# A change to a kernel

A Trainium2 kernel in raw Bass. Each change is traced through the code before it is run; then its result is given, and at the end why.

## The inputs

From the reference program:

~~~python
D_MODEL = 1024
BATCH = 1
SEQ = 256
DEPTH = 2
CHUNK = 64
Q_BLOCK = 128
EPS = 1e-6
N_A_LAYERS = DEPTH // 2
N_B_LAYERS = DEPTH - N_A_LAYERS
A_HEADS = 6
A_HEAD_DIM = 128
A_WIDTH = A_HEADS * A_HEAD_DIM
CONV_K = 4
B_HEADS = 6
QK_NOPE = 128
QK_ROPE = 64
V_HEAD = 128
Q_LORA = 256
KV_LORA = 256
B_WIDTH = B_HEADS * V_HEAD
ROPE_THETA = 10000.0
N_MEM = 256
MEM_HEADS = 4
MEM_HEAD_DIM = 64
MEM_WIDTH = MEM_HEADS * MEM_HEAD_DIM
D_FF = 2816
MIX_WIDTH = A_WIDTH + MEM_WIDTH
A_IN = 4 * A_WIDTH + 2 * A_HEADS + MEM_WIDTH
B_IN = Q_LORA + MEM_WIDTH
DEPTH_2 = 1
SSM_EXPAND = 2
SSM_D_INNER = SSM_EXPAND * D_MODEL
SSM_HEAD_DIM = 64
SSM_HEADS = SSM_D_INNER // SSM_HEAD_DIM
SSM_GROUPS = 8
SSM_HEADS_PER_GROUP = SSM_HEADS // SSM_GROUPS
SSM_STATE = 128
SSM_CONV = 4
SSM_CHUNK = 128
SSM_CONV_DIM = SSM_D_INNER + 2 * SSM_GROUPS * SSM_STATE
ATT_HEADS = 8
ATT_HEAD_DIM = 128
ATT_WIDTH = ATT_HEADS * ATT_HEAD_DIM
MOBA_BLOCK = 256
MOBA_TOPK = 3
N_BRANCHES = 2
LN_EPS = 1e-5
def setup_inputs(seed=0):
    out = dict(first_inputs(seed))
    for name, value in second_inputs(seed + 1).items():
        if name != "x":
            out[name + "_2"] = value
    for name, value in third_inputs(seed + 2).items():
        if name != "x":
            out[name + "_3"] = value
    return out
def setup_inputs(seed=0):
    import zlib
    import numpy as np
    out = dict(_drawn_inputs(seed))
    spreads = {}
    factors = {'mem_norm': 7.171,
     'b_q_norm': 6.995,
     'kv_in_norm': 4.39,
     'kv_lat_norm': 4.418,
     'ffn_norm_3': 6.903,
     'mix_norm_3': 22.776,
     'b_scale_3': 3.243}
    for name, (base, spread) in spreads.items():
        noise = np.random.default_rng([zlib.crc32(name.encode()), seed]).standard_normal(out[name].shape)
        drawn = base * np.exp(spread * noise) if base else spread * noise
        out[name] = __import__('jax').numpy.asarray(drawn.astype(out[name].dtype))
    for name, factor in factors.items():
        out[name] = (out[name] * factor).astype(out[name].dtype)
    return out
~~~

## The kernel

This version passes the check below. Parts that the changes do not touch are left out, as marked.

~~~python
from contextlib import ExitStack, contextmanager
import numpy as np
import concourse.bass as bass
from concourse import mybir
F32 = mybir.dt.float32
F32R = mybir.dt.float32r
I32 = mybir.dt.int32
ALU = mybir.AluOpType
ACT = mybir.ActivationFunctionType
AX_X = mybir.AxisListType.X
P = 128
D = 1024
# ... lines 13 to 20 left out
LEAD = 3
# ... lines 22 to 24 left out
NH = 6
DK = 128
MEM = 256
MH, MD = 4, 64
ROPE = 64
LAT = 256
GRP = 8
HPG = 4
SH = GRP * HPG
# ... lines 34 to 79 left out
    def up(self, by=1):
        self.sent += by
        return self.sem, by
class Core:
    def __init__(self, nc, ctx, A):
        self.nc, self.ctx, self.A = nc, ctx, A
# ... lines 86 to 95 left out
        self.acc = ctx.enter_context(nc.psum_tensor("acc", [P, 4, 512], F32))
# ... lines 97 to 100 left out
        self.params = self.sb("params", [P, 4 * P])
        self.head_rows = self.sb("ssm_rows", [P, 3, SH])
        self.landed = [self.lasting(f"weights_landed_{s}") for s in range(SLOTS)]
        self.rounded = ctx.enter_context(nc.semaphore("weights_rounded"))
        self.split = ctx.enter_context(nc.semaphore("weights_split"))
# ... lines 106 to 109 left out
        self.turned, self.fed_hi, self.fed = (self.lasting("input_" + s) for s in ("turned", "rounded", "split"))
# ... lines 111 to 126 left out
    def c(self, name):
        a, b = CONSTS[name]
        return self.const[:, a:b]
    def count_of(self, name):
        if name not in self.semaphores:
            self.semaphores[name] = Count(self.ctx.enter_context(self.nc.semaphore(name)))
        return self.semaphores[name]
# ... lines 134 to 152 left out
    def rows(self, w, r0, kc):
# ... lines 154 to 159 left out
        _, kc, cols, _ = self.items[n]
        return self.raw[:, n % SLOTS, 0:kc * cols]
    def item(self, n):
        _, kc, cols, _ = self.items[n]
        return [w[:, n % SLOTS, 0:kc * cols].rearrange("p (k n) -> p k n", k=kc) for w in (self.wh, self.wl)]
    def load_weights(self, sp, upto=None):
        while self.issued < min(len(self.items), self.taken + SLOTS if upto is None else upto):
# ... lines 167 to 171 left out
            for cols, src in parts:
                sp.dma_start(self.raw_item(n).rearrange("p (k n) -> p k n", k=kc)[:, :, cols], src).then_inc(*landed.up(16))
            self.landing.append(landed.sent)
            self.issued += 1
    def round_weights(self, act, upto):
        upto = min(upto, self.taken + LEAD)
        while self.n_rounded < min(len(self.items), upto):
            n = self.n_rounded
            _, kc, cols, gain = self.items[n]
            raw, hi = self.raw_item(n), self.item(n)[0]
            act.wait_ge(self.landed[n % SLOTS].sem, self.landing[n])
            if gain is None:
                last = self.nc.scalar.activation(self.wh[:, n % SLOTS, 0:kc * cols], raw, ACT.Copy)
            else:
                g = self.g[gain[0]]
                for k in range(kc):
                    last = self.nc.scalar.activation(hi[:, k, :], raw[:, k * cols:(k + 1) * cols], ACT.Copy,
                                                     scale=g[:, gain[1] + k:gain[1] + k + 1])
            last.then_inc(self.rounded, 1)
            self.n_rounded += 1
# ... lines 192 to 211 left out
    def project(self, pe, n, out, pair, before=None):
# ... lines 213 to 287 left out
    def last_rows(self, pe, n, pairs, tail, before):
# ... lines 289 to 299 left out
        if tail.early:
            tail.feed.turn(pe, 0)
        before(5)
        self.quarter(pe, n, pairs[0], order[3], False, False).then_inc(self.used, 1)
        if tail.early:
            tail.feed.turn(pe, 1)
# ... lines 306 to 323 left out
class Feed:
    def __init__(self, K, src, order, gain=None, norm=False, row=False):
        self.K, self.src, self.order, self.gain, self.norm, self.row = K, src, order, gain, norm, row
        self.turns_left = 4
    def begin(self, ready, late=False):
        K = self.K
        self.late = late
        self.ready = ready
        self.n, K.feeds = K.feeds, K.feeds + 1
# ... lines 333 to 339 left out
    def turn(self, pe, i):
        K = self.K
        t, half = self.order[i]
        pe.wait_ge(*self.ready(i))
        if i >= 2:
            pe.wait_ge(*K.fed(4 * self.n + i - 1))
        for c in range(4):
            at = half * 512 + c * P
            last = K.nc.tensor.transpose(self.bank(i)[:, c * P:(c + 1) * P], self.src[:, t, at:at + P], K.c("ident"))
        last.then_inc(*K.turned.up())
        self.turns_left -= 1
    def round_quarter(self, act, i):
        K, nc = self.K, self.K.nc
        t, half = self.order[i]
        act.wait_ge(*K.turned(4 * self.n + i + 1))
# ... lines 355 to 365 left out
        K, nc = self.K, self.K.nc
# ... lines 367 to 379 left out
    def square_rows(self, act):
        K, nc = self.K, self.K.nc
        if self.norm:
            for t in range(NT):
# ... lines 384 to 386 left out
                nc.scalar.activation(junk, self.src[:, t, :], ACT.Square, accum_out=K.root[:, t:t + 1])\
# ... lines 388 to 391 left out
    def invert_root(self, dve):
        K, nc = self.K, self.K.nc
# ... lines 394 to 398 left out
        if self.row:
            nc.vector.tensor_tensor(K.diag[:, :, :], K.c("ident").unsqueeze(1).to_broadcast([P, NT, P]),
# ... lines 401 to 407 left out
        K = self.K
# ... lines 409 to 412 left out
        K = self.K
# ... lines 414 to 421 left out
    def before_chunk(self, pe, k):
        if k == 0:
            while self.turns_left > (0 if self.late else 1):
                self.turn(pe, 4 - self.turns_left)
        if k == 2 and self.turns_left:
            self.turn(pe, 3)
# ... lines 428 to 430 left out
    def scalar_part(self, act):
        pass
    def vector_part(self, dve):
        pass
class FeedTail:
    early = True
    def __init__(self, K, feed):
        self.K, self.feed, self.order = K, feed, feed.order
    def begin(self):
        K = self.K
# ... lines 441 to 443 left out
    def reserve(self, e):
        pass
    def sync_part(self, sp):
        pass
    def scalar_part(self, act):
        K, feed = self.K, self.feed
# ... lines 450 to 457 left out
        K, feed = self.K, self.feed
# ... lines 459 to 469 left out
class NormTail:
    early = False
    order = BY_TOKENS
    def __init__(self, K, feed, gain, bias=None, first_tokens=False):
        self.K, self.feed, self.rows = K, feed, [v for v in (gain, bias) if v is not None]
# ... lines 475 to 478 left out
        K = self.K
# ... lines 480 to 484 left out
    def sync_part(self, sp):
        K = self.K
# ... lines 487 to 489 left out
        for i, row in enumerate(self.rows):
# ... lines 491 to 493 left out
        K, nc, feed = self.K, self.K.nc, self.feed
# ... lines 495 to 506 left out
    def vector_part(self, dve, last_item, alpha, scale_of):
        K, nc, feed = self.K, self.K.nc, self.feed
# ... lines 509 to 513 left out
        def norm(t):
# ... lines 515 to 523 left out
            if t == 0:
                dve.wait_ge(*K.rows_loaded(self.loaded_at + 16 * len(self.rows)))
# ... lines 526 to 558 left out
class Input:
    def __init__(self, K, src, chunks=DC, pair=None):
        self.K, self.src, self.chunks = K, src, chunks
        self.hi, self.lo = pair or (K.hi, K.lo)
        self.before = 0
        self.rounded, self.split = K.count_of("source_rounded"), K.count_of("source_split")
    def round_chunk(self, act, c):
        if c == 0:
            self.before = self.rounded.sent
        self.K.nc.scalar.activation(self.hi[:, c % DC, :], self.src[:, c, :], ACT.Copy).then_inc(*self.rounded.up())
    def split_chunk(self, dve, c):
        dve.wait_ge(*self.rounded(self.before + c + 1))
        self.K.nc.vector.tensor_tensor(self.lo[:, c % DC, :], self.src[:, c, :], self.hi[:, c % DC, :].bitcast(F32),
# ... lines 572 to 580 left out
    def sum_row(self, pe):
        pass
    def copy_row(self, act):
        pass
    def await_row(self, dve):
        pass
def plan_ffn(K, gate, up, g0, u0, down, gain, between=None):
    for s in range(NF):
# ... lines 589 to 592 left out
        if s:
            K.rows(down, (s - 1) * FSTEP, 2)
    K.rows(down, (NF - 1) * FSTEP, 2)
def plan_rows(K, w):
    for r in range(0, w.shape[0], 2 * P):
        K.rows(w, r, 2)
def plan_columns(K, w, c0, n, gain=None):
    for c in range(c0, c0 + n, FSTEP):
        K.columns(w, c, min(FSTEP, c0 + n - c), w.shape[0] // P, gain)
# ... lines 602 to 615 stand in the diff
        groups.append((names, v.rearrange("n (c p) -> (n c) p", p=P)))
    K.g, pieces, at = {}, [], 0
    for names, v in groups:
        n = v.shape[0]
        for i, name in enumerate(names):
            K.g[name] = K.params[:, at + i * n // len(names):at + (i + 1) * n // len(names)]
        done = 0
        while done < n:
            k = min(n - done, P - (at + done) % P)
            pieces.append(((at + done) // P, (at + done) % P, k, v[done:done + k, :]))
# ... lines 626 to 637 stand in the diff
            for t in range(NT):
                sp.dma_start(K.x[:, t, :], A["x"][0, t * P:(t + 1) * P, :]).then_inc(*x_loaded[t].up(16))
            K.load_weights(sp)
            sp.dma_start(K.const[:, split_at:], A["consts"][:, split_at:]).then_inc(*K.constants_loaded.up(16))
            for i, row in enumerate((A["a_log_2"], A["dt_bias_2"], A["d_skip_2"])):
                sp.dma_start(K.head_rows[:, i, :], row.rearrange("(a h) -> a h", a=1).to_broadcast([P, SH]))\
                    .then_inc(*K.constants_loaded.up(16))
# ... lines 645 to 652 stand in the diff
            K.round_weights(act, 2)
            feed.square_rows(act)
# ... lines 655 to 673 stand in the diff
            K.split_weights(dve, LEAD)
def rms_norm(K, src, dst, gain, chunks=DC, squares=None):
    nc = K.nc
    squared, summed, rooted, inverse, normed = (K.count_of("norm_" + s) for s in
                                                ("squared", "summed", "rooted", "inverse", "normed"))
    sq = K.h if squares is None else squares
    with ExitStack() as e, K.stage() as (block, _):
# ... lines 681 to 685 left out
        def _(act):
            for c in range(0, chunks, 2):
                nc.scalar.activation(sq[:, c:c + 2, :], src[:, c:c + 2, :], ACT.Square).then_inc(*squared.up())
# ... lines 689 to 698 left out
        def _(dve):
# ... lines 700 to 702 left out
            for c in range(chunks):
                nc.vector.scalar_tensor_tensor(out=dst[:, c, :], in0=src[:, c, :], scalar=gain[:, c:c + 1],
                                               in1=wide_root[:, 1, :], op0=ALU.mult, op1=ALU.mult).then_inc(*normed.up())
def ffn(K, feed, tail, alpha=1.0, join=True, keys=None, gain_row=None):
    nc, norm = K.nc, feed.norm
    gated, gscaled, silued, hidden, hrounded, hsplit = (K.count_of(s) for s in (
# ... lines 709 to 711 left out
    with ExitStack() as e:
# ... lines 713 to 716 left out
        if gain_row is not None:
            grow = e.enter_context(K.fresh("residual_gain", [P, D], F32))
            gain_loaded, renormed = K.count_of("inputs_loaded"), K.count_of("norm_normed")
        with K.stage(3 * NF + early + late, join=join) as (block, n0):
# ... lines 721 to 736 left out
            def _(pe):
# ... lines 738 to 753 left out
                for s in range(NF):
                    before = feed.before_chunk if s == 0 else None
                    K.arrived(pe, a_item(s))
                    if s >= 2:
                        pe.wait_ge(*(gscaled if norm else silued)(s - 1))
# ... lines 759 to 784 left out
            def _(act):
                feed.copy_row(act)
                for s in range(NF):
# ... lines 788 to 799 left out
                    nc.scalar.activation(sg[:, s % 2, :, :], gr[:, s % 2, :, :] if norm else two(gate_bank(s)), ACT.Silu)\
                        .then_inc(*silued.up())
# ... lines 802 to 822 left out
            def _(dve):
                for s in range(NF):
# ... lines 825 to 830 left out
                    if norm:
                        dve.wait_ge(*gated(s + 1))
                        if s >= 2:
                            dve.wait_ge(*silued(s - 1))
# ... lines 835 to 838 left out
                    dve.wait_ge(*silued(s + 1))
# ... lines 840 to 867 left out
def project_out(K, src, chunks, tail, alpha=1.0, inp=None):
    nc, passed = K.nc, inp
    inp = inp or Input(K, src, chunks=chunks)
    items = chunks // 2
    with ExitStack() as e, K.stage(items, join=passed is not None) as (block, n0):
# ... lines 873 to 916 left out
def project_features(K, src, chunks, dst, pair=None):
    nc = K.nc
    added = K.count_of("output_added")
    inp = Input(K, src, chunks=chunks, pair=pair)
# ... lines 921 to 956 left out
    with K.stage(join=True) as (block, _):
# ... lines 958 to 963 left out
def attend(K, heads, terms, v_of, out_of, scale, mask=None, width=P):
    nc = K.nc
    scored, scaled, maxed, negated, exped, inverse, normed, turned, turned_copied, mixed, copied = (
        K.count_of("attention_" + s) for s in ("scored", "scaled", "maxed", "negated", "exped", "inverse",
                                             "normed", "turned", "turned_copied", "mixed", "copied"))
    with ExitStack() as e:
# ... lines 970 to 973 left out
        rows = lambda h: slice(64 * (h % 2), 64 * (h % 2) + 64) if width == 64 else slice(0, P)
        with K.stage() as (block, _):
# ... lines 976 to 979 left out
            def _(pe):
# ... lines 981 to 991 left out
                for h in range(heads + 1):
                    if h + 2 < heads:
                        scores(h + 2)
                    if h < heads:
# ... lines 996 to 998 left out
                        for t in range(NT):
                            for kt in range(NT):
                                last = nc.tensor.transpose(K.work[:, 2 + h % 2, kt * T + t * P:kt * T + (t + 1) * P],
                                                           p_[:, h % 2, t, kt * P:(kt + 1) * P], K.c("ident"))
                        last.then_inc(*turned.up())
                    if h >= 1:
                        g = h - 1
                        pe.wait_ge(*turned_copied(g + 1))
                        if g >= 2:
                            pe.wait_ge(*copied(g - 1))
                        for kt in range(NT):
                            last = nc.tensor.matmul(K.acc[rows(g), g % 2, 0:T], v_of(g, kt), pT[:, g % 2, kt, :],
# ... lines 1011 to 1013 left out
            def _(dve):
                for h in range(heads + 3):
# ... lines 1016 to 1040 left out
                    if h >= 3:
                        g = h - 3
                        dve.wait_ge(*mixed(g + 1))
                        nc.vector.tensor_copy(out_of(g), K.acc[rows(g), g % 2, 0:T]).then_inc(*copied.up())
            @block.scalar
            def _(act):
                for h in range(heads + 1):
                    if h < heads:
                        act.wait_ge(*negated(h + 1))
                        if h >= 2:
                            act.wait_ge(*turned(h - 1))
# ... lines 1052 to 1055 left out
                    if h >= 1:
                        g = h - 1
                        act.wait_ge(*turned(g + 1))
# ... lines 1059 to 1062 left out
def group_norm(K, src, groups, per, scale_width, floor, combine, scratch, squares):
# ... lines 1064 to 1066 left out
    pairs, columns = groups // 2, groups * NT
    with ExitStack() as e:
        sq, diag = squares, scratch
        col = e.enter_context(K.fresh("norm_columns", [P, 2, columns], F32))
        bank = lambda g: K.work[:, g % 4, :].rearrange("p (a t) -> p a t", a=2)
        steps = len(combine(0, bank(0)))
        with K.stage() as (block, _):
# ... lines 1074 to 1077 left out
            def _(act):
                for g in range(pairs):
                    if g >= 2:
                        act.wait_ge(*summed(g - 1))
                    nc.scalar.activation(sq[:, g % 2, :, :], src[:, 2 * g * per:2 * (g + 1) * per, :], ACT.Square)\
                        .then_inc(*squared.up())
                act.wait_ge(*averaged(1))
                nc.scalar.activation(col[:, 0, :], col[:, 0, :], ACT.Sqrt).then_inc(*rooted.up())
# ... lines 1086 to 1103 left out
            def _(dve):
                def make_diagonals(g):
                    if g >= 2:
                        dve.wait_ge(*rowed(g - 1))
                    nc.vector.tensor_tensor(
                        diag[:, g % 2, :, :], K.c("ident").unsqueeze(1).to_broadcast([P, 2 * NT, P]),
                        col[:, 1, 2 * NT * g:2 * NT * (g + 1)].unsqueeze(2).to_broadcast([P, 2 * NT, P]), ALU.mult)\
                        .then_inc(*spread.up())
                dve.wait_ge(*summed(pairs))
                nc.vector.scalar_tensor_tensor(out=col[:, 0, :], in0=K.acc[:, 0, 0:columns], scalar=1.0 / scale_width, in1=floor,
                                               op0=ALU.mult, op1=ALU.add).then_inc(*averaged.up())
                dve.wait_ge(*rooted(1))
                nc.vector.reciprocal(col[:, 1, :], col[:, 0, :]).then_inc(*inverse.up())
# ... lines 1117 to 1125 left out
def delta_mixer(K, feed):
    nc, A = K.nc, K.A
    N = NH * NT
    with ExitStack() as e:
# ... lines 1130 to 1154 left out
        def row(col):
            return col.unsqueeze(2).to_broadcast([P, N, P])
# ... lines 1157 to 1160 left out
        zeroed, first_tap, tap, silued = (K.count_of("conv_" + s) for s in ("zeroed", "raw_ready", "tap_added", "silued"))
        loaded, emptied = K.count_of("inputs_loaded"), K.count_of("projection_scaled")
# ... lines 1163 to 1168 left out
        turned, copied = K.count_of("transposed"), K.count_of("copied")
        prod = products
        with K.stage(11, join=True) as (block, n0):
            bank = lambda i: K.work[:, i % 3, :]
            two = lambda b: b.rearrange("p (m t) -> p m t", m=2)
            rstd = lambda rows, m: K.rstd[0:rows, 0:T].unsqueeze(1).to_broadcast([rows, m, T])
# ... lines 1175 to 1179 left out
            def _(pe):
# ... lines 1181 to 1192 left out
                def turn(j):
                    if j:
                        pe.wait_ge(*copied(j))
                    src = qkv[:, NH:2 * NH, :] if j < 3 else qkv[:, 2 * NH:3 * NH, :]
                    for i in range(4):
                        hh, t = 2 * (j % 3) + i // 2, i % 2
                        last = nc.tensor.transpose(K.acc[:, 3, i * P:(i + 1) * P], src[:, hh, t * P:(t + 1) * P], K.c("ident"))
                    last.then_inc(*turned.up())
# ... lines 1201 to 1215 left out
                for t in range(NT):
                    last = nc.tensor.transpose(K.work[:, 3, 2 * NH * t:2 * NH * (t + 1)], baT[:, 0, t * P:(t + 1) * P],
                                               K.c("ident")[0:2 * NH, 0:2 * NH])
# ... lines 1219 to 1222 left out
                pe.wait_ge(*inputs(1))
                sum_lengths(0)
                item(5)
                sum_lengths(1)
# ... lines 1227 to 1233 stand in the diff
                pe.wait_ge(*spread(1))
# ... lines 1235 to 1245 stand in the diff
                sum_lengths(4)
                item(9)
                sum_lengths(5)
                item(10)
                pe.wait_ge(*masked_once(1))
                pe.wait_ge(*spread(2))
                spread_rows(K.c("ident"))
                pe.wait_ge(*silued(9))
                turn(3)
                pe.wait_ge(*emptied(11))
                multiply(K.work, qT)
                turn(4)
                turn(5)
            @block.scalar
            def _(act):
                def weigh_first_tap(c):
                    if c >= 2:
                        act.wait_ge(*silued(c - 1))
                    act.wait_ge(*emptied(c + 2))
                    for m in range(2):
                        last = nc.scalar.activation(total[:, c % 2, m, :], pad[:, c % 2, m, 0:T], ACT.Copy,
                                                    scale=taps[0][:, chunk(c) + m:chunk(c) + m + 1])
                    last.then_inc(*first_tap.up())
                def silu(c):
                    act.wait_ge(*tap(6 * (c + 1)))
                    nc.scalar.activation(qkv[:, chunk(c):chunk(c) + 2, :], total[:, c % 2, :, :], ACT.Silu).then_inc(*silued.up())
                    if c < 6:
                        act.wait_ge(*silued(c + 1))
# ... lines 1274 to 1276 left out
                def take(j):
                    act.wait_ge(*turned(j + 1))
                    if j < 3:
                        nc.scalar.activation(ktok[:, 4 * j:4 * j + 4, :].rearrange("p n d -> p (n d)"), K.acc[:, 3, :], ACT.Copy)\
                            .then_inc(*copied.up())
                    else:
                        for i in range(4):
                            n = 4 * (j - 3) + i
                            last = nc.scalar.activation(vtok[:, n, :], K.acc[:, 3, i * P:(i + 1) * P], ACT.Copy, scale=beta[:, n:n + 1])
                        last.then_inc(*copied.up())
                act.dma_start(al[:, 0, :], A["a_A_log"][0:1, :].to_broadcast([P, NH])).then_inc(*loaded.up(16))
                act.dma_start(al[:, 1, :], A["a_dt_bias"][0:1, :].to_broadcast([P, NH])).then_inc(*loaded.up(16))
                K.round_weights(act, n0 + LEAD)
# ... lines 1290 to 1300 stand in the diff
                    if c == 1:
                        act.wait_ge(*inputs(1))
                        nc.scalar.activation(h_t(beta), ba[:, :, 0:NH].rearrange("p t h -> p h t"), ACT.Exp, scale=-1.0)
                        nc.scalar.activation(al[:, 0, :], al[:, 0, :], ACT.Exp)
                        nc.scalar.activation(e_, e_, ACT.Exp).then_inc(*exped.up())
# ... lines 1306 to 1438 left out
        with K.stage() as (block, _):
# ... lines 1440 to 1443 left out
            def _(pe):
                def multiply_first(q):
# ... lines 1446 to 1452 left out
                    for j in range(4):
                        n = 4 * (q % G) + j
                        last = nc.tensor.matmul(first_bank(q)[:, j * P:(j + 1) * P], CT[:, n, :],
                                                K.c("ident") if q < G else X[:, n, :], start=True, stop=True)
# ... lines 1457 to 1472 left out
            def _(dve):
# ... lines 1474 to 1476 left out
                ident = K.c("ident").unsqueeze(1).to_broadcast([P, 4, P])
# ... lines 1478 to 1480 left out
                for q in range(STEPS):
                    r = parts(q)
                    if q < G:
                        dve.wait_ge(*first(q + 1))
                        nc.vector.tensor_tensor(X[:, r, :], ident, four(first_bank(q)), ALU.subtract).then_inc(*updated.up())
                        nc.vector.tensor_tensor(XT[:, r, :], ident, CT[:, r, :], ALU.subtract).then_inc(*updated.up())
# ... lines 1487 to 1537 left out
        with K.stage(3) as (block, n0):
# ... lines 1539 to 1553 left out
            def six(bank0, hh, rows=slice(0, P)):
                return K.work[rows, bank0 + hh // 4, (hh % 4) * P:(hh % 4 + 1) * P]
            def flat(bank0, rows=slice(0, P)):
                return K.work[rows, bank0:bank0 + 2, :].rearrange("p b i -> p (b i)")[:, 0:NH * P]\
# ... lines 1558 to 1634 left out
class MemoryKeys:
    early, late = 0, 4
    def __init__(self, K, e):
        self.K = K
        sb = lambda name, shape, dt=F32: e.enter_context(K.fresh(name, shape, dt))
        self.mem, self.col = sb("mem_tokens", [P, NT, D]), sb("mem_columns", [P, 3, NT])
        self.hi, self.lo = sb("mem_hi", [P, DC, T], F32R), sb("mem_lo", [P, DC, T], F32R)
        self.loaded, self.passed, self.turned = (K.count_of(s) for s in ("inputs_loaded", "projection_passed_on", "transposed"))
# ... lines 1643 to 1654 stand in the diff
            for c in range(4):
                at = half * 512 + c * P
                last = K.nc.tensor.transpose(K.acc[:, j, c * P:(c + 1) * P], self.mem[:, t, at:at + P], K.c("ident"))
            last.then_inc(*self.turned.up())
    def expand(self, pe, n):
        K, nc = self.K, self.K.nc
# ... lines 1661 to 1674 left out
    def prepare(self, act):
        K, nc, col = self.K, self.K.nc, self.col
        act.wait_ge(*self.loaded(16))
        for t in range(NT):
            nc.scalar.activation(self.lo[:, 4 * t:4 * t + 4, :].rearrange("p c i -> p (c i)"), self.mem[:, t, :], ACT.Square,
                                 accum_out=col[:, 0, t:t + 1]).then_inc(*self.squared.up())
        act.wait_ge(*self.squared(NT))
# ... lines 1682 to 1688 stand in the diff
        for t in range(NT):
            nc.vector.tensor_scalar(self.mem[:, t, :], self.mem[:, t, :], col[:, 2, t:t + 1], None, ALU.mult)\
                .then_inc(*self.normed.up())
    def square(self, act):
# ... lines 1693 to 1701 stand in the diff
                                              scale=K.g["mem_norm"][:, at:at + 1])
# ... lines 1703 to 1708 stand in the diff
            for c in range(4):
                at = 4 * half + c
                last = K.nc.vector.scalar_tensor_tensor(
                    out=self.lo[:, at, t * P:(t + 1) * P], in0=K.acc[:, j, c * P:(c + 1) * P],
# ... lines 1713 to 1716 left out
        K, nc = self.K, self.K.nc
# ... lines 1718 to 1722 left out
    def sines(self, act):
        pass
    def angles(self, dve):
        pass
    def tables(self, dve):
        pass
class LatentKeys:
# ... lines 1730 to 1733 left out
    def __init__(self, K, e):
        self.K = K
        sb = lambda name, shape, dt=F32: e.enter_context(K.fresh(name, shape, dt))
        K.k_nope, K.k_rope = sb("k_nope", [P, NH, T]), sb("k_rope", [ROPE, 1, T])
        K.v_mla = sb("v_mla", [P, NT, NH * P])
        K.cos, K.sin = sb("cos", [ROPE, T]), sb("sin", [ROPE, T])
# ... lines 1740 to 1742 left out
        self.loaded, self.scaled, self.passed = (K.count_of(s) for s in (
            "inputs_loaded", "projection_scaled", "projection_passed_on"))
# ... lines 1745 to 1751 left out
        K = self.K
# ... lines 1753 to 1755 left out
        K = self.K
# ... lines 1757 to 1761 left out
        K, nc = self.K, self.K.nc
# ... lines 1763 to 1785 left out
    def prepare(self, act):
        pass
# ... lines 1788 to 1791 left out
        K, nc = self.K, self.K.nc
# ... lines 1793 to 1799 left out
        K, nc = self.K, self.K.nc
# ... lines 1801 to 1814 left out
        K, nc = self.K, self.K.nc
# ... lines 1816 to 1821 left out
        K, nc = self.K, self.K.nc
# ... lines 1823 to 1833 left out
        K, nc, ang, k = self.K, self.K.nc, self.ang, self.turns
# ... lines 1835 to 1852 left out
        K, nc = self.K, self.K.nc
# ... lines 1854 to 1858 left out
def latent_mixer(K, feed, tail):
    nc = K.nc
    HEADS, W = MH + NH, P + ROPE
    with ExitStack() as e:
# ... lines 1863 to 1868 left out
        scored, scaled, maxed, negated, exped, inverse, normed, turned, taken, mixed, rounded, split = (
            K.count_of("attention_" + s) for s in (
                "scored", "scaled", "maxed", "negated", "exped", "inverse", "normed", "turned", "turned_copied", "mixed",
# ... lines 1872 to 1879 left out
        rows = lambda h: slice(64 * (h % 2), 64 * (h % 2) + 64) if h < MH else slice(0, P)
        chunk = lambda h: h // 2 if h < MH else h - MH + 2
        scale = lambda h: MD ** -0.5 if h < MH else W ** -0.5
        with K.stage(8, join=True) as (block, n0):
# ... lines 1884 to 1892 left out
            def _(pe):
                def scores(h):
                    if h >= 2:
                        pe.wait_ge(*scaled(h - 1))
                    for t in range(NT):
                        if h < MH:
                            ts = tokens[t][0]
                            last = nc.tensor.matmul(K.work[:, h % 2, t * T:(t + 1) * T], qm[rows(h), h // 2, ts],
                                                    K.mem_k[rows(h), 1, h // 2, :], start=True, stop=True)
# ... lines 1902 to 1908 left out
                def turn(h):
                    pe.wait_ge(*normed(2 * h + 2))
                    if h:
                        pe.wait_ge(*taken(h))
                    if h < MH:
                        for t in range(NT):
                            for kt in range(NT):
                                last = nc.tensor.transpose(K.work[:, 2, kt * T + t * P:kt * T + (t + 1) * P],
                                                           p_[:, h % 2, t, kt * P:(kt + 1) * P], K.c("ident"))
                    else:
                        for at in range(3):
                            last = nc.tensor.transpose(K.work[:, 2, at * P:(at + 1) * P], flat(p_, h)[:, at * P:(at + 1) * P],
                                                       K.c("ident"))
                    last.then_inc(*turned.up())
                def mix(h):
# ... lines 1924 to 1926 left out
                    for kt in range(NT):
                        if h < MH:
                            last = nc.tensor.matmul(K.work[rows(h), 3, 0:T], K.mem_v[:, 1, kt, h * MD:(h + 1) * MD], pT[:, h % 2, kt, :],
# ... lines 1930 to 1977 left out
                turn(0)
                expand(1)
                scores(3)
                turn(1)
# ... lines 1982 to 1985 left out
                turn(2)
# ... lines 1987 to 1992 left out
                turn(3)
# ... lines 1994 to 1996 left out
                for h in range(MH, HEADS):
# ... lines 1998 to 2007 left out
                    turn(h)
# ... lines 2009 to 2017 left out
            def _(act):
                def exps(h):
                    act.wait_ge(*negated(h + 1))
                    if h >= 2:
                        act.wait_ge(*turned(h - 1))
# ... lines 2023 to 2026 left out
                def take(h):
                    act.wait_ge(*turned(h + 1))
# ... lines 2029 to 2032 left out
                def attended(h):
                    act.wait_ge(*mixed(h + 1))
                    nc.scalar.activation(K.hi[rows(h), chunk(h), :], K.work[rows(h), 3, 0:T], ACT.Copy).then_inc(*rounded.up())
# ... lines 2036 to 2081 left out
            def _(dve):
# ... lines 2083 to 2109 left out
                def attended(h):
                    dve.wait_ge(*rounded(h + 1))
                    nc.vector.tensor_tensor(K.lo[rows(h), chunk(h), :], K.work[rows(h), 3, 0:T],
                                            K.hi[rows(h), chunk(h), :].bitcast(F32), ALU.subtract).then_inc(*split.up())
# ... lines 2114 to 2173 left out
def hybrid_attention(K, feed, dtT):
    nc, bg = K.nc, K.g["b_gate"]
    with ExitStack() as e:
# ... lines 2177 to 2182 left out
        valued, passed, scored, scaled, maxed, negated, exped, inverse, normed, turned, taken, mixed, rounded, split, opened, gated = (
            K.count_of("attention_" + s) for s in (
                "values", "projected", "scored", "scaled", "maxed", "negated", "exped", "inverse", "normed", "turned",
                "turned_copied", "mixed", "attended_rounded", "attended_split", "gate_opened", "gated"))
        with K.stage(21, join=True) as (block, n0):
# ... lines 2188 to 2195 left out
            def _(pe):
# ... lines 2197 to 2212 left out
                def turn(h):
                    pe.wait_ge(*normed(2 * h + 2))
                    if h >= 2:
                        pe.wait_ge(*taken(h - 1))
                    for at in range(3):
                        last = nc.tensor.transpose(K.acc[:, 2 + h % 2, at * P:(at + 1) * P], flat(p_, h)[:, at * P:(at + 1) * P],
                                                   K.c("ident"))
                    last.then_inc(*turned.up())
# ... lines 2221 to 2266 left out
            def _(act):
# ... lines 2268 to 2270 left out
                def copy_turned(h):
                    act.wait_ge(*turned(h + 1))
# ... lines 2273 to 2291 left out
                for hs in range(8):
# ... lines 2293 to 2296 left out
                    if hs >= 2:
                        act.wait_ge(*turned(hs - 1))
# ... lines 2299 to 2366 left out
def hybrid_conv(K, xbc, xdt, btok, zt, dtT, dt, dt2, dskip, before):
# ... lines 2368 to 2371 left out
    opened, zeroed, raw, tap, silued, vec, exps, small, summed, turned, copied = (K.count_of("conv_" + s) for s in (
# ... lines 2373 to 2375 left out
    with ExitStack() as e:
        pad = e.enter_context(K.fresh("conv_pad", [P, 2, 2, 3 + T], F32))
        summed_taps = e.enter_context(K.fresh("conv_sum", [P, 2, 2, T], F32))
        with K.stage(ITEMS + 2, join=True) as (block, n0):
# ... lines 2380 to 2383 left out
            def _(pe):
                def turn(i):
                    pe.wait_ge(*silued(i + 1))
                    if i >= 3:
                        pe.wait_ge(*copied(i - 2))
                    for t in range(1 if i < 4 else NT):
                        for m in range(2):
                            last = nc.tensor.transpose(K.acc[:, 1 + i % 3, t * T + m * P:t * T + (m + 1) * P],
                                                       xbc[:, 2 * pair_of(i) + m, t * P:(t + 1) * P], K.c("ident"))
                    last.then_inc(*turned.up())
# ... lines 2394 to 2411 left out
            def _(act):
                def silu(i):
                    act.wait_ge(*tap(6 * i + 6))
                    c = 2 * pair_of(i)
                    nc.scalar.activation(xbc[:, c:c + 2, :], summed_taps[:, i % 2, :, :], ACT.Silu).then_inc(*silued.up())
                act.wait_ge(*before)
                K.round_weights(act, n0 + LEAD)
                for i in range(ITEMS):
                    act.wait_ge(K.used, n0 + i + 1)
                    if i >= 2:
                        act.wait_ge(*silued(i - 1))
# ... lines 2423 to 2449 left out
            def _(dve):
                def take(i):
                    dve.wait_ge(*turned(i + 1))
# ... lines 2453 to 2461 left out
                    last.then_inc(*copied.up())
# ... lines 2463 to 2465 left out
                for i in range(ITEMS):
                    K.split_weights(dve, n0 + i + 1 + LEAD)
                    dve.wait_ge(*raw(i + 1))
                    if i >= 2:
                        dve.wait_ge(*silued(i - 1))
# ... lines 2471 to 2531 left out
def hybrid_gates(K, xbc, xlo, zt, before, tail):
    nc, bg = K.nc, K.g["b_gate"]
    silued, gated, squared, summed, rooted, inverse, spread, rowed, normed, rounded, split, opened, mixed, added, hi_ready, lo_ready = (
# ... lines 2535 to 2537 left out
    with ExitStack() as e:
# ... lines 2539 to 2541 left out
        diag, col = sb("y_diagonals", [P, 2, 2 * NT, P]), sb("y_columns", [P, 2, GRP * NT])
        tmp = zt[:, :, :, :].rearrange("p b m t -> p b (m t)")
        with K.stage(18, join=True) as (block, n0):
# ... lines 2545 to 2553 left out
            def _(pe):
# ... lines 2555 to 2563 left out
                def rows(r):
# ... lines 2565 to 2570 left out
                for i in range(2, 12):
                    if i >= 4:
                        pe.wait_ge(*(silued(i - 3) if i < 10 else opened(2 * (i - 9))))
# ... lines 2574 to 2599 left out
            def _(act):
# ... lines 2601 to 2609 left out
                for i in range(8):
                    if i >= 2:
# ... lines 2612 to 2614 left out
                        nc.scalar.activation(zt[:, i % 2, :, :], K.work[:, i % 2, :].rearrange("p (m t) -> p m t", m=2), ACT.Silu)\
                            .then_inc(*silued.up())
# ... lines 2617 to 2642 left out
            def _(dve):
# ... lines 2644 to 2650 left out
                def inverted(half):
                    dve.wait_ge(*rooted(half + 1))
                    cols = slice(4 * NT * half, 4 * NT * (half + 1))
                    nc.vector.reciprocal(col[:, 1, cols], col[:, 0, cols]).then_inc(*inverse.up())
# ... lines 2655 to 2669 left out
                for i in range(8):
# ... lines 2671 to 2676 left out
                    if i >= 2:
                        dve.wait_ge(*silued(i - 1))
# ... lines 2679 to 2705 left out
def state_space(K, xbc, xdt, btok, dt2, dskip, before):
    nc = K.nc
    da, acum, edec = dt2[:, 0, :], dt2[:, 1, :], dt2[:, 3, :]
    with ExitStack() as e:
# ... lines 2710 to 2721 left out
        with K.stage(join=True) as (block, _):
# ... lines 2723 to 2820 left out
            def _(act):
                def spread(q):
# ... lines 2823 to 2825 left out
                    col = da[:, t * SH + HPG * g:t * SH + HPG * (g + 1)]
# ... lines 2827 to 2848 left out
        before = hybrid_attention(K, x_in, dtT)
# ... lines 2850 to 2857 left out
        before = hybrid_conv(K, xbc, xdt, btok, zt, dtT, dt, dt2, dskip, before)
        before = state_space(K, xbc, xdt, btok, dt2, dskip, before)
# ... lines 2860 to 2862 left out
        project_out(K, None, DC, tail, alpha=ALPHA, inp=passed)
def gating_mixer(K, feed, tail):
    nc, A = K.nc, K.A
    with ExitStack() as e:
# ... lines 2867 to 2872 left out
        loaded, turned, masked, step, rooted, spread, mixed, gated, multiplied, activated = (K.count_of(s) for s in (
# ... lines 2874 to 2877 left out
        with K.stage(24, join=True) as (block, n0):
# ... lines 2879 to 2892 left out
            def _(pe):
# ... lines 2894 to 2929 left out
                for i in range(8):
# ... lines 2931 to 2933 left out
                    if i == 4:
                        pe.wait_ge(*loaded(32))
                        for b in range(2):
                            for j in range(4):
                                last = nc.tensor.transpose(K.acc[:, 2 + b, j * P:(j + 1) * P], ws[:, 4 * b + j, :], K.c("ident"))
                            last.then_inc(*turned.up())
# ... lines 2940 to 2983 left out
            def _(dve):
                def mask_weights():
                    for b in range(2):
                        dve.wait_ge(*turned(b + 1))
# ... lines 2988 to 3050 left out
def pool_mixer(K, feed, tail):
    nc = K.nc
    PAD, scale = 16, K.g["pool_scale"]
    with ExitStack() as e:
# ... lines 3055 to 3058 left out
        cleared, step, ready = (K.count_of(s) for s in ("copied", "pool_step", "pool_ready"))
        scaled, rounded, split = (K.count_of(s) for s in ("projection_scaled", "source_rounded", "source_split"))
        y_rounded, y_split = K.count_of("attention_attended_rounded"), K.count_of("attention_attended_split")
        with K.stage(12, join=True) as (block, n0):
# ... lines 3063 to 3117 left out
            def _(dve):
                K.split_weights(dve, n0 + LEAD)
                for m in (a, b, c):
                    nc.vector.memset(m[:, :, 0:PAD], 0.0).then_inc(*cleared.up())
                feed.await_row(dve)
                dve.wait_ge(*cleared(3))
                for j in range(4):
# ... lines 3125 to 3131 left out
                    src = a
                    for n in range(g + 1):
# ... lines 3134 to 3137 left out
                        src = dst
# ... lines 3139 to 3162 left out
        K = Core(nc, ctx, A)
        memory = ctx.enter_context(ExitStack())
        K.mem_k = memory.enter_context(K.fresh("mem_keys", [P, 2, 2, MEM], F32))
        K.mem_v = memory.enter_context(K.fresh("mem_values", [P, 2, NT, MH * MD], F32))
# ... lines 3167 to 3250 left out
        ffn(K, plain[0], tails[0], alpha=ALPHA, gain_row=A["final_norm"])
# ... lines 3252 to 3275 left out
    arrays, A = {}, {}
# ... lines 3277 to 3279 left out
        A[name] = nc.dram_tensor(f"in_{name}", a.shape, mybir.dt.from_np(a.dtype), kind="ExternalInput").ap()
# ... lines 3281 to 3284 left out
~~~

## The check

Each version is built for the chip and then run in the instruction-level simulator with its race detector on. The run must end, and the outputs must be finite and agree with the reference within bounds. A version can fail by a data race, a semaphore race, a deadlock, NaN or inf, wrong values, a read of memory that it has not written, or a refusal by the build. The simulator fills memory that was never written with NaN and refuses most reads of bytes that still belong to an earlier tile.

## Change 1, to the kernel above

~~~diff
--- before.py
+++ after.py
@@ -602,14 +602,16 @@
 def start(K, feed):
     nc, A = K.nc, K.A
     rows = K.ctx2.enter_context(K.fresh("vector_rows", [P, 4, P], F32))
+    K.vector_rows = rows
     cleared, turned, copied = (K.count_of(s) for s in ("rows_cleared", "transposed", "copied"))
     first_constants, vectors_loaded = K.count_of("identity_loaded"), K.count_of("vectors_loaded")
     x_loaded = [K.count_of(f"x_tile_{t}_loaded") for t in range(NT)]
     vectors = [("mem_norm", A["mem_norm"]), ("kv_in", A["kv_in_norm"]), ("kvlat", A["kv_lat_norm"]), ("bq", A["b_q_norm"][0]),
                ("aout", A["a_out_norm"][0]), ("conv_b", A["conv_b_2"]), ("ssm_norm", A["ssm_norm_w_2"]),
                ("b_gate", A["b_gate_2"]), ("final", A["final_norm"]), ("v_gain", A["a_v_norm_3"][0]), ("pool_scale", A["b_scale_3"][0])]
-    groups = [([name], v.rearrange("(c p) -> c p", p=P)) for name, v in vectors]
-    for names, v in ((["ffn1_0", "ffn1_1"], A["ffn1_norm"]), (["mix_0", "mix_1"], A["mix_norm"]),
+    groups = [(["ffn1_0", "ffn1_1"], A["ffn1_norm"].rearrange("n (c p) -> (n c) p", p=P))]
+    groups += [([name], v.rearrange("(c p) -> c p", p=P)) for name, v in vectors]
+    for names, v in ((["mix_0", "mix_1"], A["mix_norm"]),
                      (["ffn2_0", "ffn2_1"], A["ffn2_norm"]), (["mix3_0", "mix3_1"], A["mix_norm_3"]),
                      (["ffn3_00", "ffn3_01", "ffn3_10", "ffn3_11"], A["ffn_norm_3"].rearrange("a b d -> (a b) d")),
                      ([f"conv_a{k}" for k in range(4)], A["a_conv"][0]), ([f"conv_s{k}" for k in range(4)], A["conv_w_2"])):
@@ -626,12 +628,17 @@
             done += k
         at += n
     assert at <= 4 * P
+    _, _, urgent, urgent_src = pieces.pop(0)
+    K.first_params = urgent
     split_at = CONSTS["tri64"][0]
     with K.stage(join=True) as (block, _):
         feed.begin(lambda i: x_loaded[feed.order[i][0]](16))
         @block.gpsimd
         def _(pool):
             nc.gpsimd.memset(rows[:, :, :], 0.0).then_inc(*cleared.up())
+            pool.wait_ge(*cleared(1))
+            for tile, p, k, src in pieces:
+                nc.gpsimd.dma_start(rows[p:p + k, tile, :], src).then_inc(*vectors_loaded.up(16))
         @block.sync
         def _(sp):
             sp.dma_start(K.const[:, 0:split_at], A["consts"][:, 0:split_at]).then_inc(*first_constants.up(16))
@@ -645,8 +652,7 @@
         @block.scalar
         def _(act):
             act.wait_ge(*cleared(1))
-            for tile, p, k, src in pieces:
-                act.dma_start(rows[p:p + k, tile, :], src).then_inc(*vectors_loaded.up(16))
+            act.dma_start(rows[0:urgent, 0, :], urgent_src).then_inc(*first_constants.up(16))
             for i in range(4):
                 feed.round_quarter(act, i)
             act.wait_ge(*copied(1))
@@ -655,19 +661,16 @@
             K.round_weights(act, LEAD)
         @block.tensor
         def _(pe):
-            pe.wait_ge(*first_constants(16))
+            pe.wait_ge(*first_constants(32))
+            nc.tensor.transpose(K.acc[:, 0, 0:urgent], rows[0:urgent, 0, :], K.c("ident")[0:urgent, 0:urgent]).then_inc(*turned.up())
             for i in range(4):
                 feed.turn(pe, i)
-            pe.wait_ge(*vectors_loaded(16 * len(pieces)))
-            for tile in range(4):
-                last = nc.tensor.transpose(K.acc[:, 0, tile * P:(tile + 1) * P], rows[:, tile, :], K.c("ident"))
-            last.then_inc(*turned.up())
         @block.vector
         def _(dve):
+            dve.wait_ge(*turned(1))
+            nc.vector.tensor_copy(K.params[:, 0:urgent], K.acc[:, 0, 0:urgent]).then_inc(*copied.up())
             for i in range(4):
                 feed.split_quarter(dve, i)
-            dve.wait_ge(*turned(1))
-            nc.vector.tensor_copy(K.params[:, :], K.acc[:, 0, :]).then_inc(*copied.up())
             dve.wait_ge(*copied(1))
             K.split_weights(dve, 2)
             feed.invert_root(dve)
@@ -1227,7 +1230,7 @@
                 pe.wait_ge(*decay(1))
                 nc.tensor.matmul(K.work[:, 3, 0:N], K.c("tri64"), g, start=True, stop=True)
                 nc.tensor.matmul(K.work[:, 3, N:2 * N], K.c("same64"), g, start=True, stop=True).then_inc(*summed.up())
-                pe.wait_ge(*silued(3))
+                pe.wait_ge(*silued(1))
                 turn(0)
                 item(6)
                 feed.await_row(pe)
@@ -1235,11 +1238,13 @@
                 spread_rows(K.c("tri64"))
                 pe.wait_ge(*cumulated(1))
                 sum_lengths(2)
+                pe.wait_ge(*silued(2))
                 turn(1)
                 item(7)
+                pe.wait_ge(*silued(3))
+                turn(2)
                 pe.wait_ge(*rooted(1))
                 sum_lengths(3)
-                turn(2)
                 item(8)
                 pe.wait_ge(*decayed(1))
                 multiply(K.acc, kT)
@@ -1290,11 +1295,12 @@
                 feed.copy_row(act)
                 K.round_weights(act, n0 + 1 + LEAD)
                 for c in range(9):
-                    weigh_first_tap(c)
-                    K.round_weights(act, n0 + c + 2 + LEAD)
                     if c == 6:
                         act.wait_ge(*lengths(3))
                         nc.scalar.activation(rk, K.work[:, 3, 2 * N:3 * N], ACT.Sqrt, bias=K.c("epsilon")[:, 0:1]).then_inc(*rooted.up())
+                    K.round_weights(act, n0 + c + 2 + LEAD)
+                    weigh_first_tap(c)
+                    if c == 6:
                         take(1)
                     if c:
                         silu(c - 1)
@@ -1643,12 +1649,18 @@
         self.squared, self.rooted, self.inverse, self.normed = (
             K.count_of("norm_" + s) for s in ("squared", "rooted", "inverse", "normed"))
         self.rounded, self.split = K.count_of("source_rounded"), K.count_of("source_split")
+        self.vectors_loaded, self.vectors_copied = K.count_of("vectors_loaded"), K.count_of("copied")
     def sync_part(self, sp):
         sp.dma_start(self.mem[:, :, :], self.K.A["mem"][0].rearrange("(t p) d -> p t d", p=P)).then_inc(*self.loaded.up(16))
     def project(self, pe, n):
-        pass
+        K = self.K
+        pe.wait_ge(*self.vectors_loaded(0))
+        for tile in range(4):
+            last = K.nc.tensor.transpose(K.acc[:, 1, tile * P:(tile + 1) * P], K.vector_rows[:, tile, :], K.c("ident"))
+        last.then_inc(*self.turned.up())
     def sum_squares(self, pe):
         K = self.K
+        pe.wait_ge(*self.vectors_copied(1))
         for j in range(4):
             t, half = j // 2, j % 2
             pe.wait_ge(*self.normed(t + 1))
@@ -1682,7 +1694,9 @@
         nc.scalar.activation(col[:, 1, :], col[:, 0, :], ACT.Sqrt, bias=K.c("epsilon")[:, 0:1], scale=1.0 / D)\
             .then_inc(*self.rooted.up())
     def scale(self, dve):
-        nc, col = self.K.nc, self.col
+        K, nc, col = self.K, self.K.nc, self.col
+        dve.wait_ge(*self.turned(1))
+        nc.vector.tensor_copy(K.params[:, K.first_params:], K.acc[:, 1, K.first_params:]).then_inc(*self.vectors_copied.up())
         dve.wait_ge(*self.rooted(1))
         nc.vector.reciprocal(col[:, 2, :], col[:, 1, :]).then_inc(*self.inverse.up())
         dve.wait_ge(*self.inverse(1))
@@ -1693,9 +1707,10 @@
         pass
     def root_and_round(self, act):
         K = self.K
+        act.wait_ge(*self.vectors_copied(1))
         for j in range(4):
             t, half = j // 2, j % 2
-            act.wait_ge(*self.turned(j + 1))
+            act.wait_ge(*self.turned(j + 2))
             for c in range(4):
                 at = 4 * half + c
                 last = K.nc.scalar.activation(self.hi[:, at, t * P:(t + 1) * P], K.acc[:, j, c * P:(c + 1) * P], ACT.Copy,
@@ -1703,6 +1718,7 @@
             last.then_inc(*self.rounded.up())
     def normalise(self, dve):
         K = self.K
+        dve.wait_ge(*self.vectors_copied(1))
         for j in range(4):
             t, half = j // 2, j % 2
             dve.wait_ge(*self.rounded(j + 1))
~~~

### Trace

1. The diff in order.
- `start`: `K.vector_rows = rows`; the `ffn1_norm` group moves to the front of `groups`.
- `start`: the first piece is popped as `urgent`; the other piece DMAs move from scalar to gpsimd, on `vectors_loaded`.
- `start`, scalar: one DMA into `rows[0:urgent, 0, :]`, on `first_constants`.
- `start`, PE and DVE: one small transpose into `acc` bank 0, copied to `params[:, 0:urgent]` ahead of the feed work.
- `delta_mixer`, PE: `turn(0)`, `turn(1)`, `turn(2)` wait for `silued` 1, 2, 3, and `turn(2)` moves before `rooted(1)`.
- `delta_mixer`, scalar: the `rooted` activation and `round_weights` move before `weigh_first_tap(c)`.
- `MemoryKeys`: `project` transposes four row tiles into `acc` bank 1, `scale` copies them to `params`, and the users wait for `copied`; `turned(j + 1)` becomes `turned(j + 2)`.

2. Piece arithmetic. The `ffn1_norm` view holds n × 8 rows with two names, so 16 rows if n = 2. It starts at `at = 0`, so it is one piece: tile 0, partition 0, k = 16. `pop(0)` gives `urgent = 16`. The `K.g` slices for `ffn1_0` and `ffn1_1` are columns 0:8 and 8:16 of `params`. The later copy `K.params[:, 16:]` from `K.acc[:, 1, 16:]` has 496 columns on both sides. Reordering the groups does not change their total, so the `4 * P` assertion still holds.

3. Do the row DMAs race with the memset? The scalar DMA and the gpsimd DMAs each follow a wait for `cleared(1)`. Their partition ranges are disjoint. The SBUF destinations are legal for both issuing queues. Closed.

4. Can `first_constants(32)` be met early? It has two contributions of 16, the sync constant load and the urgent load. The Trainium skill warns that intermediate counts of DMAs sharing a semaphore identify nothing; 32 is the full sum, so both have landed. The old wait for 16 is replaced, and the printed `start` has no other waiter on it.

5. The small transpose has input [16, 128], identity [16, 16] and output [128, 16], fp32, in one bank. DVE waits for `turned(1)` and copies 16 columns. Scalar waits for `copied(1)` before it rounds gained weights. Could a feed turn hit bank 0 during that copy? The old code wrote bank 0 after the fourth turn with only a vectors wait, and its feed quarters could still be unread then; a passing version with that order needs the feed banks to be elsewhere. `bank` itself is left out. The new chain is also acyclic: DMA, PE, DVE, then the feed work. Scalar rounds feed quarters before it waits for `copied(1)`, and DVE makes that copy without needing those feed quarters rounded: of scalar it needs only the urgent DMA, issued before them.

6. What does `vectors_loaded(0)` wait for? The class behind it is only partly printed. Two facts bear on it. `root_and_round` used `turned(j + 1)` on "transposed", a semaphore `start` had already raised once, so a call counts from the stage's start. `before` tuples are awaited in later joined stages, which fits values that keep growing and not clears. A call with 0 then means every increment queued before this stage: 16 for each remaining piece. That is again a full sum, so the gpsimd DMAs have landed when PE reads the rows. The urgent rows were covered on PE by `first_constants(32)`.

7. Do the rows still exist at that read? They belong to `K.ctx2`, not to a local stack in `start`. The point where `ctx2` closes is left out. The joined start stage would already make a release at its end hazardous, so a longer life fits the printed form, but no printed line proves it.

8. Counts in the ffn stage. `project` raises `turned` to 1; `sum_squares` raises it to 2, 3, 4, 5. `root_and_round` with j = 0, 1 and 3 waits for 2, 3 and 5: right. `scale` waits for `turned(1)`, copies bank 1, and raises `copied` to 1. `sum_squares` waits for that before it overwrites bank 1 at j = 1. Its wait for `normed` needs DVE to pass `scale`, which needs only `project` and `rooted`. If PE runs `project` before `sum_squares`, no cycle appears. The call sites are left out; `MemoryKeys.early` is 0, but the former body was `pass`, so a method called regardless of early items fits.

9. Who reads columns 16 and up of `params` before the copy? `root_and_round` reads `mem_norm` after `vectors_copied(1)`, and `normalise` waits too. The first ffn's weight gains lie in columns 0:16, so DVE's write and scalar's reads there are disjoint. Rounding for the following mixer is bounded by `taken + LEAD` and comes later on the scalar queue.

10. Delta mixer, `turn`. Turn j reads K heads 2j and 2j+1. The old `silued(3)` before `turn(0)` to `turn(2)` shows that the first three silu chunks cover K. The `lengths(3)` wait before `rk` agrees. With ascending chunks, silu j gives exactly those heads, so waits of 1, 2, 3 fit. `chunk` is left out; a permuted order inside K would break this, and nothing printed suggests one.

11. Is there a cycle from moving `turn(2)`? It needs `copied(2)`, which is `take(1)` at c = 6. Scalar there waits for `lengths(3)`, which PE issued before `turn(1)`, and then for `emptied(8)`, which is item 7, issued by PE before `turn(2)`. `take(1)` needs `turned(2)`, also earlier. `rooted(1)` is raised before `take(1)`. The `acc` bank 3 reuse is still held by `copied(j)`. Closed.

12. Does moving `rooted` before `weigh_first_tap(6)` deadlock? It would if `sum_lengths(2)` depended on tap 7. In the old order tap 7 needed item 7, which followed `sum_lengths(2)` on PE, so no such dependency could exist. The activation reads `work` bank 3, and PE's next write there, `sum_lengths(3)`, waits for `rooted(1)`.

13. `round_weights` now precedes the wait for `emptied(c + 2)`. At c = 0 it rounds item 4, at c = 6 item 10. Could `wh` still be in use by an older item in that slot? `round_weights` waits only for `landed`, so safety rests on what the load waited for, in lines left out, or on `SLOTS` exceeding `LEAD`. The load issues to `taken + SLOTS` while rounding stops at `taken + LEAD`; two separate constants suggest spare slots. A load that waits for the slot's last use makes `landed` sufficient. If it does so, no cycle arises: it needs at most item c + 1 used, which PE reaches without scalar's tap c.

14. Weighing it. No printed line gives a certain fault. The riskiest new access is PE's read of `K.vector_rows` in the next stage; its landing is closed by `pe.wait_ge(*self.vectors_loaded(0))` as read in step 6. The earlier weight rounding of step 13 is second. Remaining doubt lies in the lifetime of `ctx2`, the call sites and the slot guard. The forecast is a pass.

Verdict before the run: it passes the check (chance of passing: 75 in 100).

### Result

The version passed the check. It also gave the right result on a Trainium2 chip.

## Why change 1 passed

A near version failed with a semaphore race:

~~~text
SemaphoreRace: SP (I-191) increments semaphore 131:inputs_loaded from 16 to 32 and is not ordered after PE (I-133)'s wait for it >= 16, which can be met by Activation (I-96) (incremented it to 16) and also by this update: on hardware the wait may pass after either.
~~~

From that version to this one:

~~~diff
--- before.py
+++ after.py
@@ -606,5 +606,4 @@
     cleared, turned, copied = (K.count_of(s) for s in ("rows_cleared", "transposed", "copied"))
     first_constants, vectors_loaded = K.count_of("identity_loaded"), K.count_of("vectors_loaded")
-    first_vectors = K.count_of("inputs_loaded")
     x_loaded = [K.count_of(f"x_tile_{t}_loaded") for t in range(NT)]
     vectors = [("mem_norm", A["mem_norm"]), ("kv_in", A["kv_in_norm"]), ("kvlat", A["kv_lat_norm"]), ("bq", A["b_q_norm"][0]),
@@ -654,5 +653,5 @@
         def _(act):
             act.wait_ge(*cleared(1))
-            act.dma_start(rows[0:urgent, 0, :], urgent_src).then_inc(*first_vectors.up(16))
+            act.dma_start(rows[0:urgent, 0, :], urgent_src).then_inc(*first_constants.up(16))
             for i in range(4):
                 feed.round_quarter(act, i)
@@ -663,6 +662,5 @@
         @block.tensor
         def _(pe):
-            pe.wait_ge(*first_constants(16))
-            pe.wait_ge(*first_vectors(16))
+            pe.wait_ge(*first_constants(32))
             nc.tensor.transpose(K.acc[:, 0, 0:urgent], rows[0:urgent, 0, :], K.c("ident")[0:urgent, 0:urgent]).then_inc(*turned.up())
             for i in range(4):
~~~

The fragile place is the semaphore for the urgent row load. PE's small transpose needs both the identity and `rows[0:urgent, 0, :]`.

The near version counted the urgent DMA on `inputs_loaded` and had PE run `pe.wait_ge(*first_vectors(16))`. That name is reused later: `MemoryKeys.sync_part` loads `mem` on it. The message has SP raising it from 16 to 32, unordered after PE's wait for 16; as it is reported as a race, it is not ordered after the increment that the wait counted either, so that update could meet the wait too. The SP load is likely the `mem` load; the message gives only I-191.

Here both loads that the small transpose needs use `identity_loaded`: the constants DMA on sync and the urgent DMA on scalar, 16 each. The line `pe.wait_ge(*first_constants(32))` waits for the full sum, and no printed line raises that semaphore again. The order in which the two land does not matter. The Trainium skill says an intermediate count names no bytes and only the full one means all data landed.

The rule that a later unordered increment must not be able to meet an earlier wait comes from the message. The remaining rows stay on `vectors_loaded`, read one stage later after `pe.wait_ge(*self.vectors_loaded(0))`; how a count of 0 resolves is left out.

The trace in hindsight. The forecast was right. Step 4 decided it: 16 + 16 = 32 is the full sum. It looked for other waiters and not for later increments of the semaphore, which is what the near version got wrong. Step 3 is false in "Their partition ranges are disjoint": the pieces fill more than one tile, so a gpsimd piece in a later tile starts at partition 0 again. What is disjoint is the pair of tile and partition, since only the urgent load writes tile 0, partitions 0 to 15. Its conclusion stands. Steps 5, 6, 7, 8, 10 and 13 rested on left-out lines: the feed banks, the meaning of a count of 0, the life of `ctx2`, the call sites, `chunk` and the slot guard. The pass in the simulator and the right result on the chip speak for all of these in this build.

To carry over. When a change puts a new early DMA on a named semaphore, check every later increment of that name as well as the sum awaited: an increment in a joined later stage that is ordered neither after the early wait nor after the increments that the wait counted makes it a race.
